# A change to a kernel

A Trainium2 kernel in Tile. Each change is traced through the code before it is run; then its result is given, and at the end why.

## The reference

~~~python
import numpy as np
def setup_inputs():
    batch, m, k, n = 16, 512, 1024, 768
    return {
        "x": np.random.randn(batch, m, k).astype(np.float32),
        "weight": np.random.randn(k, n).astype(np.float32),
        "bias": np.random.randn(n).astype(np.float32),
        "residual": np.random.randn(batch, m, n).astype(np.float32),
    }
def reference(x: np.ndarray, weight: np.ndarray, bias: np.ndarray,
              residual: np.ndarray) -> np.ndarray:
    return (np.matmul(x, weight) + bias + residual).astype(np.float32)
import numpy as _np_drawn
_drawn = setup_inputs
def setup_inputs():
    _np_drawn.random.seed(127224572)
    return _drawn()
~~~

## The kernel

This version passes the check below.

~~~python
from contextlib import ExitStack
import concourse.bass as bass
import concourse.tile as tile
from concourse import mybir
from concourse._compat import with_exitstack
FP32 = mybir.dt.float32
BF16 = mybir.dt.bfloat16
U32 = mybir.dt.uint32
P = 128
Q = 32
G = 8
B = 4
ORDER = ("x0a w0 bias w1 x0b r0 x1a x1b r1 x2 r2 x3 r3 x4 st0 st1 "
         "r4 x5 r5 st2 x6a x6b r6 x7a x7b r7 st3 st4+ st6 st7a st7b st7c").split()
PARTS = {"": (0, 8), "a": (0, 4), "b": (4, 8)}
LAST_PARTS = {"a": (0, 4), "b": (4, 6), "c": (6, 8)}
@with_exitstack
def kernel_body(
    ctx: ExitStack,
    tc: tile.TileContext,
    x: bass.AP,
    weight: bass.AP,
    bias: bass.AP,
    residual: bass.AP,
    out: bass.AP,
):
    nc = tc.nc
    stored = ctx.enter_context(nc.semaphore("st"))
    late = 16 * sum(name[:2] == "st" and int(name[2]) > 2 for name in ORDER)
    nc.scalar.sem_inc(stored, late)
    with tc.tile_critical(name="all", no_gpsimd_drain=True):
        emit(nc, ctx, x, weight, bias, residual, out, stored, late)
    nc.sync.wait_ge(stored, late)
def emit(nc, es, x, weight, bias, residual, out, stored, late):
    x2d = x.flatten_outer_dims()
    res2d = residual.flatten_outer_dims()
    out2d = out.flatten_outer_dims()
    M, K = x2d.shape
    N = weight.shape[1]
    R = K // P
    KH = K // 2
    n_sub = M // P
    n_grp = n_sub // G
    n_bat = n_sub // B
    chunks = [(0, 512), (512, N - 512)]
    sp, act, dve, pool, pe = nc.sync, nc.scalar, nc.vector, nc.gpsimd, nc.tensor
    def sbuf(name, shape, dtype):
        return es.enter_context(nc.sbuf_tensor(name, shape, dtype))
    R_SLOT, X_SLOT = G * N, G * K
    X1, X0 = 4 * R_SLOT, 4 * R_SLOT + X_SLOT
    data = sbuf("data", [P, X0 + X_SLOT], FP32)
    w_sb = sbuf("w_sb", [P, R, N], BF16)
    bias_rows = sbuf("bias_rows", [P, N], FP32)
    bias_bc = sbuf("bias_bc", [P, N], FP32)
    xb = sbuf("xb", [P, 2, B, R // 2, 2 * Q, 2], BF16)
    warm = sbuf("warm", [P, 1], FP32)
    tq = sbuf("tq", [P, B, R // 2, 2, Q], U32)
    xt = sbuf("xt", [P, 2, B, R // 2, P], U32)
    po = es.enter_context(nc.psum_tensor("po", [P, 4, 1024], FP32))
    sems = {"st": stored}
    def sem(name):
        if name not in sems:
            sems[name] = es.enter_context(nc.semaphore(name))
        return sems[name]
    def wait(eng, name, value):
        eng.wait_ge(sem(name), value)
    class Rising:
        def __init__(self, eng, name, first, step):
            self.eng, self.name, self.step = eng, name, step
            self.reg = eng.alloc_register(f"r_{name}")
            eng.reg_mov(self.reg, first)
        def wait(self):
            self.eng.wait_ge(sem(self.name), self.reg)
            self.eng.reg_add(self.reg, self.reg, self.step)
    EV0, TM0 = 2, 1
    def group(ap, g):
        return ap[g * G * P:(g + 1) * G * P, :].rearrange("(p j) k -> p j k", p=P)
    def span(start, size):
        return data[:, start:start + size] if isinstance(start, int) else data[:, bass.ds(start, size)]
    def x_rows(g, j, n):
        return span(X0 - (g % 2) * X_SLOT + j * K, n * K).rearrange("p (t k) -> p t k", k=K)
    def r_home(g):
        return (g % 4) * R_SLOT + ((g + 1) // n_grp) * (X0 - 3 * R_SLOT)
    def r_rows(start, j, n):
        return span(start + j * N, n * N).rearrange("p (j n) -> p j n", n=N)
    w_stage = span(3 * R_SLOT, R * N).rearrange("p (r n) -> p r n", n=N)
    w_rows = weight.rearrange("(p r) n -> p r n", p=P)
    def xb_words(c):
        return xb[:, c].rearrange("p t j a r -> p (t j a r)").bitcast(U32).rearrange(
            "p (t j q a) -> p t j q a", t=B, j=R // 2, q=2)
    def cast_x(g, half, c):
        part = x_rows(g, half * B, B)[:, :, c * KH:(c + 1) * KH]
        act.copy(out=xb[:, c],
                 in_=part.rearrange("p t (a j r) -> p t j a r", j=R // 2, r=2)).then_inc(sem("cast"), 1)
    def move_blocks(half, q):
        for m in range(P // Q):
            act.copy(out=xt[q * Q:(q + 1) * Q, half, :, :, m * Q:(m + 1) * Q],
                     in_=tq[m * Q:(m + 1) * Q, :, :, q]).then_inc(sem("mv"), 1)
    act.sem_inc(stored, -late)
    act.copy(out=warm[:], in_=nc.const_aps.tensor(0.0, [P, 1], FP32))
    xa, xo = Rising(act, "xa", 16, 16), Rising(act, "xb", 16, 16)
    tm, tqs = Rising(act, "tm", 1, 1), Rising(act, "tq", 1, 1)
    with act.Fori(0, n_grp) as g:
        for half, loaded in ((0, xa), (1, xo)):
            loaded.wait()
            cast_x(g, half, 0)
            tm.wait()
            cast_x(g, half, 1)
            tqs.wait()
            for q in (0, 1):
                move_blocks(half, q)
    def transpose_blocks():
        dve.transpose(out=tq[:], in_=xb_words(0)).then_inc(sem("tq"), 1)
    def transpose_and_move(half):
        for q in (2, 3):
            words = xb_words(1)[:, :, :, q % 2]
            for m in range(P // Q):
                ins = dve.transpose(out=xt[q * Q:(q + 1) * Q, half, :, :, m * Q:(m + 1) * Q],
                                    in_=words[m * Q:(m + 1) * Q])
        ins.then_inc(sem("tm"), 1)
    def evacuate(home, j, n):
        rt = r_rows(home, j, n)
        dve.tensor_add(out=rt, in0=po[:, j % 4:j % 4 + n, :N], in1=rt).then_inc(sem("ev"), 1)
    dve.memset(bias_rows[:], 0.0).then_inc(sem("ev"), EV0)
    dve.sem_inc(sem("tm"), TM0)
    wait(dve, "bias", 16)
    dve.stream_shuffle(out=bias_bc[:], in_=bias_rows[:], mask=[0] * 32).then_inc(sem("bb"), 1)
    cast, pt, res = Rising(dve, "cast", 1, 1), Rising(dve, "pt", 2, 2), Rising(dve, "r", 16, 16)
    with dve.Fori(0, n_grp) as g:
        for half in (0, 1):
            cast.wait()
            transpose_blocks()
            cast.wait()
            transpose_and_move(half)
            if half == 0:
                with dve.If(g > 0):
                    home = r_home(g - 1)
                    for j in (4, 6):
                        pt.wait()
                        evacuate(home, j, 2)
            else:
                res.wait()
                home = r_home(g)
                for j in (0, 2):
                    pt.wait()
                    evacuate(home, j, 2)
    last = r_home(n_grp - 1)
    wait(dve, "pt", n_sub - 2)
    evacuate(last, 4, 2)
    wait(dve, "add", 29)
    for j in (6, 7):
        wait(dve, "pt", n_sub - G + 1 + j)
        evacuate(last, j, 1)
    ev_end = EV0 + n_sub // 2 + 1
    for h in (0, 1):
        part = slice(h * (R // 2), (h + 1) * (R // 2))
        wait(pool, f"w{h}", 16)
        pool.tensor_copy(out=w_sb[:, part, :], in_=w_stage[:, part, :]).then_inc(sem("wc"), 1)
    wait(pool, "bb", 1)
    def add_bias(t):
        rt = r_rows(r_home(t // G), t % G, 2)
        pool.tensor_add(out=rt, in0=rt,
                        in1=bias_bc[:, None, :].to_broadcast((P, 2, N))).then_inc(sem("add"), 1)
    adds = 0
    added = {}
    for t in range(0, n_sub - 2, 2):
        wait(pool, "ev", EV0 + t // 2 + 1)
        add_bias(t)
        adds += 1
        added[t + 1] = adds
        if t == n_sub - G - 2:
            wait(pool, "r", 16 * n_grp)
            add_bias(n_sub - 2)
            adds += 1
            assert adds == 29
    landed = {}
    def load_into(name):
        before = landed.get(name, 0)
        landed[name] = before + 16
        if before:
            wait(sp, name, before)
        return name
    for name in ORDER:
        into = name
        if name == "bias":
            wait(sp, "ev", EV0)
            src, dst = bias[None, :].to_broadcast((P // Q, N)), bias_rows[0:P:Q, :]
        elif name[0] == "w":
            k0 = int(name[1]) * (R // 2)
            src, dst = w_rows[:, k0:k0 + R // 2, :], w_stage[:, k0:k0 + R // 2, :]
        elif name[0] == "x":
            g, part = int(name[1]), name[2:]
            j0, j1 = PARTS[part]
            if g > 1 and part != "b":
                wait(sp, "cast", 2 * (2 * g - 2))
            if g == 3:
                wait(sp, "wc", 2)
                whole = 16 * sum(n[0] == "x" and len(n) == 2 for n in ORDER)
                sp.sem_inc(sem("xb"), whole)
                landed["xb"] += whole
            into = load_into("xb" if part == "b" else "xa")
            src, dst = group(x2d, g)[:, j0:j1, :], x_rows(g, j0, j1 - j0)
        elif name[0] == "r":
            g = int(name[1])
            if g == n_grp - 1:
                wait(sp, "cast", 2 * (2 * g))
            elif g > 3:
                wait(sp, f"st{g - 4}", 16)
            into = load_into("r")
            src, dst = group(res2d, g), r_rows(r_home(g), 0, G)
        else:
            g, part = int(name[2]), name[3:]
            n = 2 if part == "+" else 1
            j0, j1 = (LAST_PARTS if g == n_grp - 1 else PARTS)[part.strip("+")]
            end = (g + n - 1) * G + j1
            if end == n_sub:
                wait(sp, "ev", ev_end)
            else:
                wait(sp, "add", added[end - 1])
            src, dst = r_rows(r_home(g), j0, j1 - j0), group(out2d, g)[:, j0:j1, :]
            if n > 1:
                src = span(r_home(g), n * R_SLOT).rearrange("p (g k) -> p g k", g=n)
                dst = out2d[g * G * P:(g + n) * G * P, :].rearrange(
                    "(g p j) n -> p g (j n)", g=n, p=P)
            if g > 2:
                into = "st"
        sp.dma_start(out=dst, in_=src).then_inc(sem(into), 16)
    wait(pe, "wc", 2)
    mv, tm, ev = Rising(pe, "mv", 8, 8), Rising(pe, "tm", TM0 + 1, 1), Rising(pe, "ev", 1, 1)
    with pe.Fori(0, n_bat) as b:
        mv.wait()
        tm.wait()
        for i in range(B):
            if i % 2 == 0:
                ev.wait()
            words = xt[:, bass.ds(b % 2, 1), i].rearrange("p o j m -> p (o j) m").bitcast(
                BF16).rearrange("p j (m r) -> p j r m", r=2)
            for k in range(R):
                lhsT = words[:, k // 2, k % 2, :]
                for c, (n0, nl) in enumerate(chunks):
                    dst, rhs = po[:, i, n0:n0 + nl], w_sb[:, k, n0:n0 + nl]
                    if c == 0:
                        ins = pe.matmul(dst, lhsT=lhsT, rhs=rhs, start=(k == 0), stop=(k == R - 1))
                    else:
                        ins = pe.add_instruction(mybir.InstMatmult(
                            name=nc.get_next_instruction_name(),
                            ins=[pe.lower_ap(rhs), pe.lower_ap(lhsT, for_matmul_weights=True)],
                            outs=[pe.lower_ap(dst)],
                            start_tensor_calc=(k == 0),
                            stop_tensor_calc=(k == R - 1),
                            tile_size=(P, P), tile_position=(0, 0), ldweights=False))
            ins.then_inc(sem("pt"), 1)
_INS = ['x', 'weight', 'bias', 'residual']
_OUTS = [((16, 512, 768), 'float32')]
def kernel(**inputs):
    import numpy as _np
    import concourse.bacc as _bacc
    import concourse.tile as _tile
    from concourse import mybir as _mybir
    from concourse.bass_utils import run_bass_kernel_spmd as _run
    nc = _bacc.Bacc("TRN2", target_bir_lowering=False, num_devices=1)
    arrays, args = {}, []
    for name in _INS:
        a = _np.ascontiguousarray(inputs[name])
        if a.dtype.kind in "iu":
            a = a.astype(_np.int64)
        arrays[f"in_{name}_dram"] = a
        args.append(nc.dram_tensor(f"in_{name}_dram", a.shape, _mybir.dt.from_np(a.dtype), kind="ExternalInput").ap())
    for i, (shape, dtype) in enumerate(_OUTS):
        dt = _mybir.dt.from_np(_np.dtype(dtype))
        args.append(nc.dram_tensor(f"out_{i}_dram", shape, dt, kind="ExternalOutput").ap())
    with _tile.TileContext(nc) as tc:
        kernel_body(tc, *args)
    r = _run(nc, [arrays], core_ids=[0])
    got = tuple(r.results[0][f"out_{i}_dram"] for i in range(len(_OUTS)))
    return got[0]
~~~

## The check

Each version is built for the chip and then run in the instruction-level simulator with its race detector on. The run must end, and the outputs must be finite and agree with the reference within bounds. A version can fail by a data race, a semaphore race, a deadlock, NaN or inf, wrong values, a read of memory that it has not written, or a refusal by the build. The simulator fills memory that was never written with NaN and refuses most reads of bytes that still belong to an earlier tile. Tile gives a tile its slot at its first write; tiles of one tag take their slots in the order in which the code first writes them, while other ready work may be reordered; a deadlock over slots is found when the kernel is built.

## Change 1, to the kernel above

~~~diff
--- before.py
+++ after.py
@@ -10,7 +10,7 @@
 Q = 32
 G = 8
 B = 4
-ORDER = ("x0a w0 bias w1 x0b r0 x1a x1b r1 x2 r2 x3 r3 x4 st0 st1 "
+ORDER = ("x0a w0 bias w1 x0b r0 x1a x1b r1 x2 r2 x3 r3 x4 st0+ "
          "r4 x5 r5 st2 x6a x6b r6 x7a x7b r7 st3 st4+ st6 st7a st7b st7c").split()
 PARTS = {"": (0, 8), "a": (0, 4), "b": (4, 8)}
 LAST_PARTS = {"a": (0, 4), "b": (4, 6), "c": (6, 8)}
@@ -74,7 +74,7 @@
             self.eng.reg_add(self.reg, self.reg, self.step)
     EV0, TM0 = 2, 1
     def group(ap, g):
-        return ap[g * G * P:(g + 1) * G * P, :].rearrange("(p j) k -> p j k", p=P)
+        return ap.rearrange("(p g j) k -> p g j k", p=P, j=G)[:, g]
     def span(start, size):
         return data[:, start:start + size] if isinstance(start, int) else data[:, bass.ds(start, size)]
     def x_rows(g, j, n):
@@ -181,7 +181,7 @@
             wait(sp, name, before)
         return name
     for name in ORDER:
-        into = name
+        into = name.rstrip("+")
         if name == "bias":
             wait(sp, "ev", EV0)
             src, dst = bias[None, :].to_broadcast((P // Q, N)), bias_rows[0:P:Q, :]
@@ -205,7 +205,7 @@
             if g == n_grp - 1:
                 wait(sp, "cast", 2 * (2 * g))
             elif g > 3:
-                wait(sp, f"st{g - 4}", 16)
+                wait(sp, f"st{(g - 4) // 2 * 2}", 16)
             into = load_into("r")
             src, dst = group(res2d, g), r_rows(r_home(g), 0, G)
         else:
@@ -220,8 +220,7 @@
             src, dst = r_rows(r_home(g), j0, j1 - j0), group(out2d, g)[:, j0:j1, :]
             if n > 1:
                 src = span(r_home(g), n * R_SLOT).rearrange("p (g k) -> p g k", g=n)
-                dst = out2d[g * G * P:(g + n) * G * P, :].rearrange(
-                    "(g p j) n -> p g (j n)", g=n, p=P)
+                dst = out2d.rearrange("(p g j) n -> p g (j n)", p=P, j=G)[:, g:g + n]
             if g > 2:
                 into = "st"
         sp.dma_start(out=dst, in_=src).then_inc(sem(into), 16)
~~~

### Trace

1. The hunks in order.
 - `ORDER`: `st0 st1` becomes `st0+`; this touches one output DMA, semaphores `st0` and `st1`, and r slots 0 and 1.
 - `group`: the row map for x, residual and out changes from g·1024 + p·8 + j to p·64 + g·8 + j.
 - `into = name.rstrip("+")`: changes the semaphore name of a plus store.
 - The r loads for g = 4, 5, 6 wait on `st{(g - 4) // 2 * 2}`.
 - The two-group store gets a new `dst`.

2. Row map. `x2d` has 8192 rows, p=128 and j=8, so the inferred g axis is 8. `[:, g]` leaves [128, 8, 1024] for x and [128, 8, 768] for residual and out. First: g=0, p=1, j=0 is row 64. Middle: g=3, p=5, j=2 is 320+24+2 = 346. Last: g=7, p=127, j=7 is 8128+56+7 = 8191. The map covers each row once. Is any tensor left on the old map? x loads, r loads and single stores all call `group`; the plus store has its own expression, p·64 + (g..g+1)·8 + j, the same map. `weight` and `bias` have no row axis of M. Each matmul output row depends only on its own x row, so moving rows is harmless when all three agree, and they do.

3. Part slices. `group(x2d, g)[:, j0:j1, :]` for x0a takes j 0..4, giving [128, 4, 1024], equal to `x_rows(0, 0, 4)`. For st7b, j 4..6 gives [128, 2, 768] on both sides. The dimensions still match.

4. Plus store shapes. For st0+, `r_home(0)` = 0 and `r_home(1)` = 6144 = `R_SLOT`, since `(g + 1) // n_grp` is 0 for both. `span(0, 12288)` becomes [128, 2, 6144]; `dst` is [128, 8, 6144] sliced 0:2, also [128, 2, 6144]. For st4+, homes 4 and 5 are again 0 and 6144, and the slice is 4:6. Both sides now run contiguously for 12288 fp32, 49,152 bytes per partition. That is under the 64 KiB row length the Trainium skill's DMA page warns about, and far from 65,535 descriptors per engine. In `(j n)`, the j step is 768, equal to the length of n, so the merge is legal.

5. Name parsing. `name[2]` of `st0+` is "0", `part` is "+", `n` is 2, and `strip` gives `PARTS[""]` = (0, 8). `into` is `st0`, and 0 > 2 is false, so it stays. st4+ strips to `st4` but `g > 2` overrides to `st`. `late` counts st3, st4+, st6, st7a, st7b, st7c: 6·16 = 96, with six DMAs on `st` adding 96. Names with no plus are unchanged.

6. When does st0+ start? `end` = 1·8+8 = 16, so SP waits `add` ≥ `added[15]`. The pool loop reaches t=14 on its eighth add, so the value is 8. Adds 1..8 cover sub-tiles 0..15, exactly slots 0 and 1. The wait for value 4 that went with the old st0 is implied by 8.

7. Can SP stall here for ever? Before it on SP are x0 to x4, w0, w1, bias and r0 to r3. Add 8 needs `ev` = 2+8 = 10. Evacuations of group 1's tiles 4..7 run in DVE trip g=2, half 0, after two casts of x2, then `pt` up to 16. x2 is already issued, as are r0 and r1. Nothing needs r4 or x5. The old st1 stood at the same point with the same value, so the queue blocks no earlier than before.

8. Slot reuse. r4 computes `(0)//2*2` = 0 and r5 computes `1//2*2` = 0: both wait `st0` ≥ 16. r6 gives 2 and waits `st2`, which is issued ahead of x6a. r7 takes the `cast` ≥ 28 branch and home X0, so it needs no store. Does `st0` at 16 cover slot 1? One DMA increments it, once, by 16, and it reads both slots. By the DMA page only the full 16 means every engine has landed, so reads of both slots are over before r4 or r5 writes. No shared-semaphore ambiguity arises; `st1` has no remaining user.

9. DRAM overlap. Stores of different groups may be in flight together and now interleave in address: st3 has rows p·64+24..31, st4+ has 32..47. Their bytes are disjoint for every p. st7a, st7b and st7c have disjoint j ranges. The final `st` wait covers groups 3 to 7. Are st0+ and st2 complete by the end? r4 and r6 wait on `st0` and `st2` in SP order, so both are.

10. Weighing: no fault found. The riskiest new access is r5's write into slot 1, closed by `wait(sp, f"st{(g - 4) // 2 * 2}", 16)` on the one DMA that reads both slots. The row map agrees across loads and stores. The forecast is a pass, with a small reserve for how the builder splits the 48 KiB runs.

Verdict before the run: it passes the check (chance of passing: 94 in 100).

### Result

The version passed the check.

## Why change 1 passed

A near version deadlocked:

~~~text
DeadlockException: Deadlock detected!
simulate(): machine quiescent with 17 timeline(s) still parked — deadlock:
  core 0 I-152: parked on SemWait { wait: SyncWait { sync_type: semaphore, id: 111, ant_name: Some("r"), wait_mode: sem_ge_reg, wait_value: None, wait_reg: Some("DVE_r_r") }, receive_overhead_ns: 11 }
  core 0 I-206: parked on SemWait { wait: SyncWait { sync_type: semaphore, id: 107, ant_name: Some("ev"), wait_mode: sem_ge_imm, wait_value: Some(19), wait_reg: None }, receive_overhead_ns: 35 }
[cut]
~~~

From that version to this one:

~~~diff
--- before.py
+++ after.py
@@ -182,5 +182,5 @@
         return name
     for name in ORDER:
-        into = name
+        into = name.rstrip("+")
         if name == "bias":
             wait(sp, "ev", EV0)
@@ -206,5 +206,5 @@
                 wait(sp, "cast", 2 * (2 * g))
             elif g > 3:
-                wait(sp, f"st{max(g - 4, 0) // 2 * 2}", 16)
+                wait(sp, f"st{(g - 4) // 2 * 2}", 16)
             into = load_into("r")
             src, dst = group(res2d, g), r_rows(r_home(g), 0, G)
~~~

The place most open to breaking was the name of the semaphore that the merged store increments. `ORDER` now holds `st0+`, while r4 and r5 both compute `st0` and wait for 16. `into = name.rstrip("+")` makes the DMA increment that same `st0`. It is one DMA over slots 0 and 1, and by the Trainium skill's DMA page the full 16 means all its data has landed, so both slots are free.

The near version kept `into = name`, so the store incremented `st0+` and nothing incremented `st0`. SP stops before r4; its own line is likely among the cut ones. The printed lines fit. After groups 0 to 3, `ev` is 2 + 16 = 18. DVE in trip 4 waits on `DVE_r_r`, which holds 16·5 = 80, for the r4 load that was never issued. Pool needs `EV0 + 32 // 2 + 1` = 19 for tile 32.

The rule comes from the code: the waited name must be the incremented name. In the kernel before the change, a separate `st0` was in `ORDER`, so `into = name` matched, and `st4+` was overridden to `st`.

The trace in hindsight. Step 5 decided it by stripping `st0+` to `st0`, and step 8 joined that to the waits of r4 and r5. Recounted: row 346, `added[15]` = 8, 6·16 = 96 on `st`, 49,152 bytes per partition and `cast` ≥ 28 all hold. The reserve in step 10 over "how the builder splits the 48 KiB runs" is settled for the build and the simulator; a chip run is not run. Step 10 names r5's write as the riskiest access, and its wait is sound only through the name match that step 5 established.

To carry over. When stores are merged under a new list entry whose name also serves as the semaphore name, derive both the incremented name and every waited name as strings, and check that they are equal for each later load.
